# A change to a kernel

A Trainium2 kernel in raw Bass. Each change is traced through the code before it is run; then its result is given, and at the end why.

## The inputs

From the reference program:

~~~python
D_MODEL = 2048
BATCH = 1
SEQ = 256
DEPTH = 1
CHUNK = 64
Q_BLOCK = 128
HEAD_DIM = 128
D_MIX = D_MODEL
D_SB = D_MIX // 2
D_CH = D_MIX - D_SB
N_HEADS_SB = D_SB // HEAD_DIM
N_HEADS_CH = D_CH // HEAD_DIM
LEFT_CHUNKS = 8
BAND = LEFT_CHUNKS + 1
REL_CLIP = 256
N_REL = REL_CLIP + CHUNK
D_IN = 4 * D_SB + 4 * D_CH
NORM_EPS = 1e-6
NEG_BIG = -1e30
MLA_NOPE = 128
MLA_ROPE = 64
MLA_V = 128
MLA_HEADS = D_MODEL // MLA_V
MLA_Q_RANK = 768
MLA_KV_RANK = 512
MLA_QK = MLA_NOPE + MLA_ROPE
ROPE_THETA = 10000.0
SWA_HEAD_DIM = 64
SWA_HEADS = D_MODEL // SWA_HEAD_DIM
SWA_KV_HEADS = 4
SWA_GROUP = SWA_HEADS // SWA_KV_HEADS
WINDOW = 128
BLOCK = 128
REL_BUCKETS = 32
REL_MAX_DIST = 128
D_FF = 5632
CONV_WIDTH = 3
EPS = 1e-6
NEG = -1e30
MLA_IN = MLA_Q_RANK + MLA_KV_RANK + MLA_ROPE
SWA_Q = SWA_HEADS * SWA_HEAD_DIM
SWA_KV = SWA_KV_HEADS * SWA_HEAD_DIM
N_BRANCH = 2
IN_COLS = MLA_IN + SWA_Q + 2 * SWA_KV + N_BRANCH * D_MODEL
_drawn_inputs = setup_inputs
def setup_inputs(seed=0):
    out = dict(first_inputs(seed))
    for name, value in second_inputs(seed + 1).items():
        if name != "x":
            out[name + "_2"] = value
    return out
def setup_inputs(seed=0):
    import zlib
    import numpy as np
    out = dict(_drawn_inputs(seed))
    spreads = {}
    factors = {'norm_g': 6.122,
     'q_norm_g': 8.0,
     'k_norm_g': 8.0,
     'rel_bias': 8.0,
     'g_q_lat_2': 50.392,
     'g_kv_lat_2': 23.096,
     'sinks_2': 56.128,
     'conv_b_2': 200.0,
     'c_2': 3.509,
     'w_ada_2': 3.298,
     'b_ada_2': 8.0,
     'g_pre_mix_2': 8.0,
     'g_post_mix_2': 8.0,
     'w_in_2': 4.818,
     'w_uq_2': 5.144,
     'w_ukv_2': 4.839,
     'rel_bias_2': 44.38,
     'w_o_2': 4.82,
     'g_pre_ffn_2': 8.0,
     'g_post_ffn_2': 8.0,
     'w_up_2': 4.689,
     'conv_w_2': 4.679,
     'w_down_2': 4.686}
    for name, (base, spread) in spreads.items():
        noise = np.random.default_rng([zlib.crc32(name.encode()), seed]).standard_normal(out[name].shape)
        drawn = base * np.exp(spread * noise) if base else spread * noise
        out[name] = __import__('jax').numpy.asarray(drawn.astype(out[name].dtype))
    for name, factor in factors.items():
        out[name] = (out[name] * factor).astype(out[name].dtype)
    return out
~~~

## The kernel

This version passes the check below. Parts that the changes do not touch are left out, as marked.

~~~python
from contextlib import ExitStack, contextmanager
import numpy as np
import concourse.bass as bass
from concourse import mybir
F32 = mybir.dt.float32
F32R = mybir.dt.float32r
BF16 = mybir.dt.bfloat16
ALU = mybir.AluOpType
ACT = mybir.ActivationFunctionType
AX = mybir.AxisListType
ds = bass.ds
P = 128
SEQ = 256
ST = SEQ // P
D = 2048
KT = D // P
PANEL = 512
SLOTS = KT // 2
# ... lines 19 to 22 left out
HD = 128
N_A = N_B = 8
# ... lines 25 to 27 left out
MLA_H, ROPE, Q_RANK, KV_RANK = 16, 64, 768, 512
QT, VT = Q_RANK // P, KV_RANK // P
LAT = Q_RANK + KV_RANK + ROPE
# ... lines 31 to 37 left out
C_ADA, C_CONVB, C_CONVW = 128, 256, 384
PARAM_ROWS = [108, 96, FT * 2, FT * 2, FT * 2, FT * 2]
SH1, SC1, GT1, SH2, SC2, GT2 = range(6)
class Tally:
# ... lines 42 to 47 left out
        if self.i is not None and key in self.stride:
# ... lines 49 to 52 left out
    def ready(self, sem, k=1):
        return self._next(("ready", sem.name), k) + self.credits.get(sem.name, 0)
    def free(self, sem, k=1):
        return self._next(("free", sem.name), k)
    def skip(self, sem, k=1, what="ready"):
        self._next((what, sem.name), k)
    @contextmanager
    def loop(self, n, **strides):
        keys = {}
        for name, k in strides.items():
            what, sem = name.split("_", 1)
            keys[(what, sem)] = k
        before = dict(self.count)
        with self.eng.Fori(0, n) as i:
            self.i, self.stride = i, keys
            yield i
            self.i = None
        for key in {*self.count, *keys}:
            moved = self.count.get(key, 0) - before.get(key, 0)
            if moved != keys.get(key, 0):
                raise ValueError(f"{key}: moved {moved}, stride {keys.get(key, 0)}")
            self.count[key] = before.get(key, 0) + n * moved
def block_kernel(nc, x, norm_g, w_in, q_norm_g, k_norm_g, rel_bias, w_out, c_2, w_ada_2, b_ada_2,
# ... lines 76 to 79 left out
    with ctx:
        def sb(name, shape, dt=F32):
# ... lines 82 to 89 left out
        def sem(name):
            s = ctx.enter_context(nc.semaphore(name))
            semaphores[name] = s
            return s
# ... lines 94 to 98 left out
        latT_hi = sb("latT_hi", [P, QT + VT, SEQ], F32R)
        latT_lo = sb("latT_lo", [P, QT + VT, SEQ], F32R)
        ada_raw = sb("ada_raw", [P, 2, 1024])
        arena = sb("arena", [P, 19584])
        def rows(at, width):
            return arena[:, at:at + ST * width].rearrange("p (s n) -> p s n", s=ST)
        X = rows(0, D)
        QKV_B = rows(0, 3 * N_B * HD)
        QKV_A = rows(6144, 3 * N_A * HD)
# ... lines 108 to 110 left out
        Q = rows(0, MLA_H * (HD + ROPE))
        KV = rows(6144, MLA_H * 2 * HD)
        LATR = rows(6144, LAT)
        QS = rows(14336, SWA_H * SWA_D)
        KVS = rows(18432, 2 * SWA_G * SWA_D)
        KR = rows(19456, ROPE)
# ... lines 117 to 128 left out
        s_sb = sb("s_sb", [P, 2, 384])
        pT = sb("pT", [P, 2, 384])
# ... lines 131 to 137 stand in the diff
        minus1 = sb("minus1", [P, P])
        below = sb("below", [P, P])
# ... lines 140 to 146 left out
        stat = sb("stat", [P, 16])
# ... lines 148 to 157 left out
        PS = ctx.enter_context(nc.psum_tensor("PS", [P, 8, 512], F32))
        B_T, B_S0, B_S1, B_P, B_O = 2, 3, 4, 5, 7
        B_G = 6
        B_UP1 = 4
        B_Z = ((4, 3), (6, 5))
        table = qkT[0:BUCKETS + 1, 0:SWA_H]
        hot = pT[0:BUCKETS + 1, 0, 0:383]
        expanded = pT[0:SWA_H, 1, 0:383]
        conv_g = [s_sb[:, 0, 0:SEQ], pT[:, 0, 0:SEQ]]
        conv_u = [s_sb[:, 1, 0:SEQ], pT[:, 1, 0:SEQ]]
        halves = [[bias[:, 2 * SEQ * b + SEQ * k:2 * SEQ * b + SEQ * (k + 1)] for k in range(2)] for b in range(2)]
        diag = stage[:, :, :, :].rearrange("p a b n -> p (a b) n")
        full = s_sb[:, :, :].rearrange("p a b -> p (a b)")[:, 0:512]
# ... lines 171 to 176 left out
        acc_free = [sem("acc_free0"), sem("acc_free1")]
# ... lines 178 to 191 left out
        act_step, dve_step, pool_step = sem("act_step"), sem("dve_step"), sem("pool_step")
        var_ready, std_ready = sem("var_ready"), sem("std_ready")
        x2_ready = sem("x2_ready")
        rows_ready = sem("rows_ready")
# ... lines 196 to 204 left out
        sb_w_done, sb_o_ready, sb_o_done = sem("sb_w_done"), sem("sb_o_ready"), sem("sb_o_done")
        ada_cols, mod_ready = sem("ada_cols"), sem("mod_ready")
# ... lines 207 to 212 stand in the diff
        conv_a, conv_d, conv_s, y_done = sem("conv_a"), sem("conv_d"), sem("conv_s"), sem("y_done")
        y_hi, y_ready = sem("y_hi"), sem("y_ready")
        down_done, bank_squared, h_ready, fin_ready = (
            sem("down_done"), sem("bank_squared"), sem("h_ready"), sem("fin_ready"))
        def give(eng, *names):
            for name in names:
                eng.nop().then_inc(semaphores[name], credits[name])
# ... lines 220 to 223 left out
        DVE_PANEL = dict(ready_hi_ready=8)
        START_B = (1, 3)
# ... lines 226 to 233 left out
        def _(sp):
            T = Tally(sp, credits)
            n_raw, n_ada, n_bias = [0], [0], [0]
            def load(src, first=False):
# ... lines 238 to 242 left out
                if len(src.shape) == 3:
                    dst = dst.rearrange("p (k n) -> p k n", k=src.shape[1])
# ... lines 245 to 376 left out
        def _(pool):
# ... lines 378 to 381 left out
            for k, (dst, v) in enumerate(((ident, 0.0), (ident_b, 0.0), (tri, -1.0), (below, 1.0), (neg_b, NEG),
                                          (ones, 1.0), (minus1, -1.0), (zero_c, 0.0))):
                nc.gpsimd.memset(dst[:], v).then_inc(pool_step, 1)
            nc.gpsimd.memset(bias[:], NEG).then_inc(pool_step, 1)
            nc.gpsimd.memset(table, NEG).then_inc(pool_step, 1)
            pool.wait_ge(pool_step, 10)
            select(ident[:], ALU.not_equal, 0, 1, -1, 1.0).then_inc(pool_step, 1)
            select(ident_b[:], ALU.not_equal, 0, 1, -1, 1.0).then_inc(pool_step, 1)
            select(tri[:], ALU.is_ge, 0, 1, -1, 0.0).then_inc(pool_step, 1)
            select(below[:], ALU.is_gt, 0, -1, 1, 0.0).then_inc(pool_step, 1)
            select(neg_b[:], ALU.is_ge, 0, 1, -1, 0.0).then_inc(pool_step, 1)
            pool.wait_ge(pool_step, 15)
            nc.gpsimd.nop().then_inc(const_ready, 1)
# ... lines 395 to 399 left out
            def stage_sb(h):
                pool.wait_ge(sb_transposed, T.free(sb_transposed))
                nc.gpsimd.tensor_copy(stage[:, :, 0, :], QKV_A[:, :, ds(h * HD, HD)])
                nc.gpsimd.tensor_copy(stage[:, :, 1, :], QKV_A[:, :, ds(h * HD + N_A * HD, HD)])\
                    .then_inc(sb_staged, 1)
            pool.wait_ge(acc_free[1], credits["acc_free1"] + 9)
# ... lines 406 to 413 left out
            nc.gpsimd.memset(bias[:, 0:384], 0.0).then_inc(pool_step, 1)
            pool.wait_ge(pool_step, 16)
            select(bias[:, 0:P], ALU.is_ge, 0, 1, -1, NEG).then_inc(mask_ready, 1)
            select(bias[:, 2 * P:3 * P], ALU.is_ge, 0, 1, -1, NEG).then_inc(mask_ready, 1)
            def rope(dst, src, done):
                half = ROPE // 2
                nc.gpsimd.tensor_tensor(tmp_r[:, :, 0:half], src[:, :, half:ROPE], sinT[:, :, 0:half], ALU.mult)
                nc.gpsimd.tensor_tensor(tmp_r[:, :, half:ROPE], src[:, :, 0:half], sinT[:, :, half:ROPE], ALU.mult)
                nc.gpsimd.tensor_tensor(dst, src, cosT, ALU.mult).then_inc(pool_step, 1)
                pool.wait_ge(pool_step, T.ready(pool_step))
                nc.gpsimd.tensor_tensor(dst, dst, tmp_r, ALU.add).then_inc(done, 1)
            T.skip(pool_step, 16)
# ... lines 426 to 429 left out
            pool.wait_ge(rows_ready, 6)
            for s in range(ST):
                nc.gpsimd.dma_start(x1_dram[s * P:(s + 1) * P, :], X[:, s, :]).then_inc(x_saved, 16)
            pool.wait_ge(rope_landed, 32)
# ... lines 434 to 439 stand in the diff
                nc.gpsimd.tensor_copy(stage[:, :, 1, :], KV[:, :, ds(h * (2 * HD), HD)])
                rope(stage_r, Q[:, :, ds(h * (HD + ROPE) + HD, ROPE)], stage_full)
            pool.wait_ge(acc_free[1], credits["acc_free1"] + 16 + 4 + 4 + 6 + 1)
# ... lines 443 to 456 left out
            pool.wait_ge(acc_free[1], credits["acc_free1"] + 16 + 4 + 4 + 6 + 8 + 1)
# ... lines 458 to 479 left out
                nc.gpsimd.dma_start(X[:, s, :], x1_dram[s * P:(s + 1) * P, :]).then_inc(x_again, 16)
            pool.wait_ge(rows_T, 8 + 8 + 8 + 5 + 8)
# ... lines 482 to 488 stand in the diff
            T = Tally(act, credits)
            n = [0]
            def split():
                m = n[0]
                n[0] += 1
                act.wait_ge(landed[m % RING], T.ready(landed[m % RING], 16))
                act.wait_ge(chunk_used, T.free(chunk_used))
                nc.scalar.activation(w_hi[:, m % RING, :], raw[:, m % RING, :], ACT.Copy).then_inc(hi_ready, 1)
            give(act, "qkT_full", "pT_full", "sb_qkT", "sb_w_done")
# ... lines 498 to 504 stand in the diff
            def root(at, n=ST):
                act.wait_ge(std_ready, T.ready(std_ready))
                r = stat[:, 8 + at:8 + at + n]
                nc.scalar.activation(r, stat[:, at:at + n], ACT.Ln).then_inc(act_step, 1)
                act.wait_ge(act_step, T.ready(act_step))
                nc.scalar.activation(r, r, ACT.Exp, scale=-0.5).then_inc(var_ready, 1)
            def columns_hi(j, dst, gain=None, shift=None, banks=B_T):
                act.wait_ge(rows_T, T.ready(rows_T))
                bank = PS[:, banks + j % 4, :]
                if gain is None:
                    last = nc.scalar.activation(dst[:, 2 * j:2 * j + 2, :], bank.rearrange("p (k t) -> p k t", k=2),
                                                ACT.Copy)
                else:
                    for k in range(2):
                        last = nc.scalar.activation(dst[:, 2 * j + k, :], bank[:, SEQ * k:SEQ * (k + 1)],
                                                    ACT.Identity, bias=shift(2 * j + k), scale=gain(2 * j + k))
# ... lines 521 to 526 left out
            def after_T(kind, j=0):
                act.wait_ge(qk_transposed, T.ready(qk_transposed))
                act.wait_ge(scores_done, T.free(scores_done))
                if kind == "b":
                    nc.scalar.activation(qkT[:, 0:SEQ], PS[:, B_T, 0:SEQ], ACT.Copy, scale=col[:, C_QN:C_QN + 1])
# ... lines 532 to 538 stand in the diff
            def after_S(kind, i=None, j=None):
                act.wait_ge(nm_full, T.ready(nm_full))
# ... lines 541 to 544 left out
                for e in range(n):
# ... lines 546 to 548 left out
                    for t, (a, b) in enumerate(((0, P), (P, 384))):
                        last = nc.scalar.activation(s_sb[:, e, a:b], s_sb[:, e, a:b], ACT.Exp,
# ... lines 551 to 553 left out
            def after_P(kind):
                act.wait_ge(p_transposed, T.ready(p_transposed))
                act.wait_ge(o_ready, T.free(o_ready))
                for e in range(2 if kind == "swa" else 1):
                    last = nc.scalar.activation(pT[:, e, :], PS[:, B_P + e, 0:384], ACT.Copy)
                last.then_inc(pT_full, 1)
            def squares_b(p):
                for s in range(ST):
                    act.wait_ge(acc_free[s], T.ready(acc_free[s]))
                    for j in range(PANEL // HD):
                        nc.scalar.activation(full[:, 0:HD], QKV_B[:, s, ds(p * PANEL + j * HD, HD)], ACT.Square,
                                             accum_out=mean_b[:, s, ds(p * (PANEL // HD) + j, 1)]).then_inc(act_step, 1)
                        act.wait_ge(act_step, T.ready(act_step))
            def sb_T():
                act.wait_ge(sb_transposed, T.ready(sb_transposed))
                act.wait_ge(sb_zdone, T.free(sb_zdone))
                nc.scalar.activation(qkT[:, 0:SEQ], PS[:, B_T, 0:SEQ], ACT.Copy, scale=float(HD ** -0.5))
                nc.scalar.activation(qkT[:, SEQ:], PS[:, B_T, SEQ:], ACT.Copy).then_inc(sb_qkT, 1)
            def sb_Z(b):
                act.wait_ge(sb_zdone, T.ready(sb_zdone))
                act.wait_ge(sb_cum, T.free(sb_cum))
                for e, w in ((0, SEQ), (1, P)):
                    nc.scalar.activation(s_sb[:, e, 0:w], PS[:, B_Z[b][e], 0:w], ACT.Abs).then_inc(act_step, 1)
                act.wait_ge(act_step, T.ready(act_step, 2))
                for e, w in ((0, SEQ), (1, P)):
                    nc.scalar.activation(s_sb[:, e, 0:w], s_sb[:, e, 0:w], ACT.Exp, scale=-1.0).then_inc(act_step, 1)
                act.wait_ge(act_step, T.ready(act_step, 2))
                for e, w in ((0, SEQ), (1, P)):
                    last = nc.scalar.activation(s_sb[:, e, 0:w], s_sb[:, e, 0:w], ACT.Ln, bias=1.0)
                last.then_inc(sb_ln, 1)
            def sb_C(b):
                act.wait_ge(sb_cum, T.ready(sb_cum))
                act.wait_ge(sb_o_ready, T.free(sb_o_ready))
                nc.scalar.activation(pT[:, 0, 0:SEQ], PS[:, B_Z[b][0], 0:SEQ], ACT.Exp)
                nc.scalar.activation(pT[:, 1, 0:P], PS[:, B_Z[b][1], 0:P], ACT.Exp).then_inc(sb_w_done, 1)
            def products(s, chunks=SLOTS):
                if s == 0:
# ... lines 591 to 601 stand in the diff
                act.wait_ge(gates_used, T.free(gates_used))
                for s in range(ST):
                    products(s)
                    nc.scalar.activation(gates[:, s, :], PS[:, s, :], func).then_inc(acc_free[s], 1)
# ... lines 606 to 609 left out
            act.nop().then_inc(var_ready, 1)
            root(0)
            act.wait_ge(par_ready, 1)
            nc.scalar.activation(silu_c[:], col[:, C_C:C_C + KT], ACT.Exp, scale=-1.0).then_inc(silu_ready, 1)
            for _ in range(AHEAD):
# ... lines 615 to 622 left out
            act.nop().then_inc(sums_b_ready, 1)
# ... lines 624 to 628 left out
            nc.scalar.activation(inv_b[:], inv_b[:], ACT.Exp, scale=-0.5).then_inc(inv_b_ready, 1)
# ... lines 630 to 635 left out
            with T.loop(4, **GATED, ready_qk_transposed=2, free_scores_done=2,
                        ready_nm_full=2, ready_p_transposed=2, free_p_transposed=2, free_o_ready=2) as i:
                for slot in range(SLOTS):
                    split()
                    if slot - 3 in START_B:
                        after_P("b")
                    if slot - 2 in START_B:
                        after_S("b")
                    if slot in START_B:
                        after_T("b")
                copy_out(lambda s: QKV_A[:, s, ds(i * PANEL, PANEL)])
# ... lines 647 to 670 left out
            for s in range(ST):
                T.skip(acc_free[s], 12)
            def x1_squares(p):
                for s in range(ST):
                    act.wait_ge(acc_free[s], T.ready(acc_free[s]))
# ... lines 676 to 683 left out
            act.nop().then_inc(var_ready, 1)
            T.skip(acc_ready, 4)
            T.skip(chunk_used, 4 * SLOTS)
            root(0)
            act.wait_ge(mod_ready, T.ready(mod_ready, 3))
# ... lines 689 to 703 stand in the diff
                    for s in range(ST):
                        act.wait_ge(acc_free[s], 1 + 16 + 4 + 3)
                        square(LATR[:, s, 0:Q_RANK], squares[:, s:s + 1])
                        square(LATR[:, s, Q_RANK:Q_RANK + KV_RANK], squares[:, ST + s:ST + s + 1])
                    act.nop().then_inc(var_ready, 1)
                if slot == 1:
                    root(2, 2 * ST)
                if slot >= 3:
# ... lines 712 to 719 stand in the diff
                for half in range(2):
# ... lines 721 to 732 stand in the diff
            panel(("mla", 0))
            with T.loop(3, **SP_, **HEADS4) as i:
# ... lines 735 to 743 left out
            def mix_squares(p):
                for s in range(ST):
                    products(s)
                    square(PS[:, s, :], squares[:, ds(p + 4 * s, 1)])
                    act.nop().then_inc(gate_ready, 1)
            first_panel(aT_hi)
            nc.scalar.preload_act_table_set("natural_log_exp_and_others")
# ... lines 751 to 758 stand in the diff
                s, half = j // 2, j % 2
                act.wait_ge(x2_ready, j + 1)
                square(X[:, s, 1024 * half:1024 * (half + 1)], squares[:, 2 * s + half:2 * s + half + 1])
            act.nop().then_inc(var_ready, 1)
            root(2)
            act.wait_ge(mod_ready, T.ready(mod_ready, 4))
            def cross(b, bank, parts=(0, 1)):
                if b == 0 and 1 in parts:
                    act.wait_ge(chunk_used, T.ready(chunk_used, SLOTS))
                for k in parts:
                    last = nc.scalar.activation(halves[b][k], PS[:, bank + 2 * k, SEQ:2 * SEQ], ACT.Copy)
                last.then_inc(conv_b, 1)
            def taps(pair, b, summed=None):
                act.wait_ge(conv_sum, summed or T.ready(conv_sum))
                act.wait_ge(y_done, T.free(y_done))
                for k, (dst, tile) in enumerate(((conv_g[b], pair), (conv_u[b], pair + FT))):
                    last = nc.scalar.activation(dst, halves[b][k], ACT.Identity,
                                                bias=col[:, ds(tile + C_CONVB, 1)],
                                                scale=col[:, ds(tile + (C_CONVW + 2 * P), 1)])
# ... lines 778 to 781 left out
            def y_split(kt, slot):
                nc.scalar.activation(aT_hi[:, slot, :], YT[:, ds(kt, 1), :].rearrange("p a t -> p (a t)"),
                                     ACT.Copy).then_inc(y_hi, 1)
            def up_panel(before, odd, last=False):
                for slot in range(SLOTS):
# ... lines 787 to 789 left out
                    if slot < 2:
                        cross(slot, (0 if odd else B_UP1) + slot)
# ... lines 792 to 795 left out
                    if last and slot == 6:
                        act.wait_ge(spread_done, 3)
                        nc.scalar.activation(ADA_GT2, PS[:, 0:4, :].rearrange("p b n -> p (b n)"), ACT.Copy)\
                            .then_inc(g_copied, 1)
                    if last and slot == 7:
                        for b in range(2):
                            cross(b, B_UP1 + b, (0,))
            first_panel(aT_hi, lambda k: gains[:, 1, k:k + 1], lambda k: mod[:, SH2, k:k + 1], banks=B_UP1)
# ... lines 804 to 841 left out
        def _(dve):
            T = Tally(dve, credits)
            n = [0]
            def split():
                m = n[0]
                n[0] += 1
                dve.wait_ge(hi_ready, T.ready(hi_ready))
                nc.vector.tensor_tensor(w_lo[:, m % RING, :], raw[:, m % RING, :], w_hi[:, m % RING, :].bitcast(F32),
                                        ALU.subtract).then_inc(lo_ready, 1)
# ... lines 851 to 855 left out
            def products(s, chunks=SLOTS):
                if s == 0:
                    dve.wait_ge(acc_ready, T.ready(acc_ready))
                else:
                    dve.wait_ge(chunk_used, T.ready(chunk_used, chunks))
            def gated(s, squares=False):
                if squares:
                    dve.wait_ge(gate_ready, T.ready(gate_ready))
                else:
                    dve.wait_ge(acc_free[s], T.ready(acc_free[s]))
# ... lines 866 to 869 left out
            def copy_out(dst, chunks=SLOTS):
                for s in range(ST):
                    products(s, chunks)
                    d = dst(s)
                    nc.vector.tensor_copy(d, PS[:, s, 0:d.shape[-1]]).then_inc(acc_free[s], 1)
# ... lines 875 to 894 left out
            def mod_sums(part, bank):
                dve.wait_ge(ada_cols, T.ready(ada_cols))
                total = tmp_b[:, 0, :]
                link(nc.vector.tensor_reduce(total, PS[:, bank:bank + 4, :].rearrange("p b (k n) -> p (b k) n", k=4),
                                             AX.X, ALU.add))
                nc.vector.tensor_tensor(mod[:, part, :], total, col[:, C_ADA + KT * part:C_ADA + KT * (part + 1)],
                                        ALU.add).then_inc(mod_ready, 1)
                T.skip(mod_ready)
# ... lines 903 to 924 left out
            def diagonals(at, n=ST):
                for j in range(n):
                    last = nc.vector.tensor_scalar(diag[:, j, :], ident[:], stat[:, 8 + at + j:9 + at + j], None,
                                                   ALU.mult)
                last.then_inc(rows_ready, 2)
# ... lines 930 to 1014 left out
            def stage_b(h):
                dve.wait_ge(qk_transposed, T.free(qk_transposed))
                src = QKV_B[:, :, 0:2 * N_B * HD].rearrange("p s (k n) -> p s k n", k=2)[:, :, :, ds(h * HD, HD)]
                r = inv_b[:, :, :].rearrange("p s (k h) -> p s k h", k=2)[:, :, :, ds(h, 1)].to_broadcast([P, ST, 2, HD])
                nc.vector.tensor_tensor(stage[:], src, r, ALU.mult).then_inc(stage_full, 1)
            def sb_P(b):
                dve.wait_ge(sb_ln, T.ready(sb_ln))
                for e, w in ((0, SEQ), (1, P)):
                    last = nc.vector.scalar_tensor_tensor(out=s_sb[:, e, 0:w], in0=PS[:, B_Z[b][e], 0:w], scalar=0.0,
                                                          in1=s_sb[:, e, 0:w], op0=ALU.max, op1=ALU.add)
                link(last)
                for e in range(2):
                    last = nc.vector.tensor_tensor(s_sb[:, e, 0:P], s_sb[:, e, 0:P], below[:], ALU.mult)
                last.then_inc(sb_spdone, 1)
            def sb_out(h):
                dve.wait_ge(sb_o_ready, T.ready(sb_o_ready))
                nc.vector.tensor_copy(QKV_A[:, :, ds(h * HD, HD)],
                                      PS[:, B_O, 0:2 * HD].rearrange("p (t n) -> p t n", t=ST)).then_inc(sb_o_done, 1)
# ... lines 1033 to 1038 left out
            diagonals(0)
# ... lines 1040 to 1043 left out
            for _ in range(AHEAD):
# ... lines 1045 to 1050 left out
            def g1(slot, kt):
                if slot % 2 == 0:
                    ada(ADA_1, slot // 2, kt)
            def g1_slot(slot, kt):
                split()
                g1(slot, kt)
            def ada_piece(acc, p, slot, kt0):
                if slot % 2 == 0:
# ... lines 1059 to 1066 stand in the diff
            nc.vector.tensor_copy(expanded, PS[0:SWA_H, B_O - 1, 0:383]).then_inc(win_ready, 1)
            with T.loop(4, **G1) as i:
# ... lines 1069 to 1074 left out
            qkv_b(5)
            with T.loop(4, **DVE_PANEL, **ADA, free_qk_transposed=2, ready_dve_step=2, ready_scores_done=2,
# ... lines 1077 to 1082 stand in the diff
                        heads_out("b", b, lambda t, e: QKV_B[:, t, ds(i * (2 * HD) + b * HD, HD)])
                    if slot - 3 in START_B:
# ... lines 1085 to 1098 stand in the diff
                return lambda t, e: QS[:, t, ds(i * PANEL + (P * j + SWA_D * e), SWA_D)]
            def heads(slot, start, before):
# ... lines 1101 to 1106 left out
                if (h := due(slot, 1, start, before)) and h[0] != "sb":
                    softmax(h[0], float((HD + ROPE) ** -0.5 if h[0] == "mla" else SWA_D ** -0.5), h[1], h[2])
            for s in range(ST):
                T.skip(acc_free[s], 12)
# ... lines 1111 to 1118 stand in the diff
            OUTP = dict(**DP, **ADA)
            def add_out(c0):
                dve.wait_ge(x_again, 32)
                for s in range(ST):
                    products(s)
                    nc.vector.tensor_tensor(X[:, s, ds(c0, PANEL)], X[:, s, ds(c0, PANEL)], PS[:, s, :],
                                            ALU.add).then_inc(acc_free[s], 1)
            first_panel(lambda slot: ada_piece(ADA_SC2, 0, slot, 0), aT_lo, aT_hi)
# ... lines 1127 to 1141 stand in the diff
            diagonals(0)
            first_panel(lambda slot: ada_piece(ADA_SC2, 0, slot, 8), aT_lo, aT_hi, lambda k: gains[:, 0, k:k + 1],
# ... lines 1144 to 1148 left out
            for slot in range(SLOTS):
                split()
                ada_piece(ADA_SC2, 3, slot, 8)
                if slot == 0:
# ... lines 1153 to 1159 stand in the diff
            T.skip(chunk_used, 4 * SLOTS)
            dve.wait_ge(acc_zeroed, 3)
            for c in range(3):
                for k in range(QT):
                    split()
                    if c * QT + k < KT:
                        ada(ADA_SH2[0], (c * QT + k) % 2, (c * QT + k) // 2)
                if c == 1:
                    mod_sums(SC2, B_UP1)
# ... lines 1169 to 1182 stand in the diff
                    if acc is not None:
                        ada_piece(acc, p, slot, 0)
# ... lines 1185 to 1189 left out
            def qs_out(p):
                copy_out(lambda s: QS[:, s, ds(p * PANEL, PANEL)])
# ... lines 1192 to 1194 left out
            def QO(s, p):
                return Q[:, s, ds(p * (4 * (HD + ROPE)), 4 * (HD + ROPE))].rearrange("p (h n) -> p h n", h=4)[:, :, 0:HD]
# ... lines 1197 to 1202 left out
            for s in range(ST):
                T.skip(acc_free[s], 4 + 4 + 6 + 8 + 4)
# ... lines 1205 to 1228 left out
            nc.vector.nop().then_inc(rows_ready, 2)
            def o_slot(slot):
                ada_piece(ADA_SH2[1], 0, slot, 8)
                if slot in (3, 6):
                    half = slot // 6
                    cols = slice(1024 * half, 1024 * (half + 1))
                    dve.wait_ge(spread_done, half + 1)
# ... lines 1236 to 1238 left out
                    dve.wait_ge(g_read, half + 1)
                    link(nc.vector.tensor_tensor(G_MIX[:, cols], B_MIX[:, cols], G_MIX[:, cols], ALU.mult))
            def o_out(i):
                for s in range(ST):
                    gated(s, squares=True)
                    nc.vector.tensor_tensor(MIX[:, s, ds(i * PANEL, PANEL)], PS[:, s, :], G_MIX[:, ds(i * PANEL, PANEL)],
                                            ALU.mult).then_inc(acc_free[s], 1)
            dve.wait_ge(acc_zeroed, 5)
            first_panel(o_slot, aT_lo, aT_hi)
# ... lines 1248 to 1256 stand in the diff
                dve.wait_ge(acc_free[s], 1 + N_PANELS)
            dve.wait_ge(x_again, 64)
            for j in range(2 * ST):
                s, cols = j // 2, slice(1024 * (j % 2), 1024 * (j % 2 + 1))
                nc.vector.scalar_tensor_tensor(out=X[:, s, cols], in0=MIX[:, s, cols], scalar=stat[:, 8 + s:9 + s],
                                               in1=X[:, s, cols], op0=ALU.mult, op1=ALU.add).then_inc(x2_ready, 1)
            mod_columns(SH2)
            mean(2, [D], 2)
            inverse_rms(2)
            diagonals(2)
# ... lines 1267 to 1290 left out
            def up_panel(before, odd, kt=None, last=False):
                for slot in range(SLOTS):
# ... lines 1293 to 1296 left out
                    if last and slot == 7:
                        for b in range(2):
                            sums(b, B_UP1 + b, (0,))
# ... lines 1300 to 1383 left out
        def _(pe):
# ... lines 1385 to 1393 left out
            def chunk(slot, kts, a_hi=None, a_lo=None, width=PANEL, k0=0):
# ... lines 1395 to 1400 left out
                for s in range(ST):
                    if slot == 0:
                        pe.wait_ge(acc_free[s], T.free(acc_free[s]))
# ... lines 1404 to 1413 left out
            def transpose_group(j, src, scale=None, banks=B_T):
                for k in range(2):
                    for s in range(ST):
                        dst = PS[:, banks + j % 4, SEQ * k + P * s:SEQ * k + P * (s + 1)]
                        if scale is None:
                            tr = pe.transpose(dst, src(s, 2 * j + k), ident[:])
                        else:
                            tr = pe.matmul(dst, src(s, 2 * j + k), diag[:, scale(2 * j + k) + s, :], start=True,
                                           stop=True)
                tr.then_inc(rows_T, 1)
            def first_panel(src, scale=None, banks=B_T, step=None, need=lambda slot: slot + 1):
                step = step or (lambda slot: chunk(slot, KT))
                pe.wait_ge(rows_ready, T.ready(rows_ready, 2))
# ... lines 1427 to 1509 left out
            def sb_O(h):
# ... lines 1511 to 1515 left out
                pe.matmul(PS[:, B_O, HD:2 * HD], pT[:, 1, 0:P], v(1), start=False, stop=True).then_inc(sb_o_ready, 1)
# ... lines 1517 to 1524 left out
            pe.matmul(PS[0:SWA_H, B_O - 1, 0:383], table, hot, start=True, stop=True).then_inc(win_cols, 1)
# ... lines 1526 to 1545 left out
            def values(kind, i, j):
                if kind == "mla":
                    return lambda s: KV[:, s, ds(i * (8 * HD) + (2 * j + 1) * HD, HD)]
# ... lines 1549 to 1566 left out
            pe.wait_ge(acc_free[0], 1 + 16)
            pe.wait_ge(acc_free[1], 1 + 16)
            first_panel(lambda s, k: (QKV_A if k < 8 else QKV_B)[:, s, P * (k % 8):P * (k % 8 + 1)])
# ... lines 1570 to 1582 left out
            for slot in range(SLOTS):
                chunk(slot, KT, width=LAT - 2 * PANEL)
# ... lines 1585 to 1596 stand in the diff
                tr = pe.transpose(PS[0:ROPE, B_O, P * s:P * (s + 1)], stage_r[:, s, :], ident[:])
            tr.then_inc(kr_T, 1)
            pe.wait_ge(kr_ready, 1)
            pe.wait_ge(ada_done, credits["ada_done"] + 64 + 32)
            ada_transpose(ADA_SC2, B_UP1)
            for c in range(3):
                for kt in range(QT):
# ... lines 1604 to 1606 left out
                    for half in range(2):
                        for s in range(ST):
                            if kt == 0 and half == 0:
                                pe.wait_ge(acc_free[s], T.free(acc_free[s], 2 if c else 1))
                            cols = slice(PANEL * half, PANEL * (half + 1))
                            mm = three(PS[:, 2 * half + s, :], latT_hi[:, kt, s * P:(s + 1) * P],
                                       latT_lo[:, kt, s * P:(s + 1) * P], w_hi[:, m, cols], w_lo[:, m, cols],
                                       kt == 0, kt == QT - 1)
                            if kt == QT - 1 and (half, s) != (1, 1):
                                mm.then_inc(acc_ready, 1)
                    mm.then_inc(chunk_used, 1)
            for s in range(ST):
                T.skip(acc_free[s], 1, "free")
            pe.wait_ge(ada_done, credits["ada_done"] + 64 + 32 + 16)
            pe.wait_ge(mod_ready, 4)
            ada_transpose(ADA_SH2[0], B_UP1)
            with T.loop(4, ready_lo_ready=4, free_acc_free0=2, free_acc_free1=2) as i:
                for j in range(2):
                    for slot in range(2):
                        chunk(slot, VT, latT_hi, latT_lo, k0=QT)
# ... lines 1627 to 1671 left out
            pe.wait_ge(acc_free[0], 1 + N_PANELS)
            pe.wait_ge(acc_free[1], 1 + N_PANELS)
# ... lines 1674 to 1763 left out
~~~

## The check

Each version is built for the chip and then run in the instruction-level simulator with its race detector on. The run must end, and the outputs must be finite and agree with the reference within bounds. A version can fail by a data race, a semaphore race, a deadlock, NaN or inf, wrong values, a read of memory that it has not written, or a refusal by the build. The simulator fills memory that was never written with NaN and refuses most reads of bytes that still belong to an earlier tile. The race detector takes semaphore waits and drains, with what follows from them, as order. Queue order serves between TensorE's matmuls and transposes, except in the row-tile case below; on another engine it does not order a compute instruction's write after an earlier compute instruction's read, whatever the distance. It also counts as data races, when nothing orders them, two engines on one PSUM bank and 32-partition quadrant, reads included; two matmuls from different row tiles of one tiling mode into one bank and quadrant; and two Pool instructions in which different Q7 cores both read or both write the same 16 partitions, the cores being counted from each operand's start partition. A wait on an engine's compute instruction covers its earlier compute instructions. Most reads of SBUF or PSUM bytes last written under another tensor's name are refused, padding included.

## Change 1, to the kernel above

~~~diff
--- before.py
+++ after.py
@@ -131,7 +131,7 @@
         bias = sb("bias", [P, 1024])
         cosT, sinT, stage_r, tmp_r = [bias[:, P * j:P * (j + 1)].rearrange("p (s n) -> p s n", s=ST)
                                       for j in range(3, 7)]
-        krT, qrT = pT[0:ROPE, 1, 0:SEQ], s_sb[0:ROPE, 1, 0:SEQ]
+        krT, qrT = pT[:, 1, 0:SEQ], s_sb[:, 1, 0:SEQ]
         ident = sb("ident", [P, P])
         ident_b = sb("ident_b", [P, P], BF16)
         tri = sb("tri", [P, P])
@@ -207,6 +207,7 @@
         win_cols, win_ready, win_stored = sem("win_cols"), sem("win_ready"), sem("win_stored")
         x_saved = sem("x_saved")
         kr_staged, kr_T, kr_ready = sem("kr_staged"), sem("kr_T"), sem("kr_ready")
+        lat_inv = sem("lat_inv")
         acc_zeroed, row_landed, ffn_row_landed = sem("acc_zeroed"), sem("row_landed"), sem("ffn_row_landed")
         spread_done, g_read, g_copied = sem("spread_done"), sem("g_read"), sem("g_copied")
         conv_b, conv_sum = sem("conv_b"), sem("conv_sum")
@@ -434,6 +435,9 @@
             pool.wait_ge(acc_free[1], credits["acc_free1"] + 16 + 4 + 3)
             rope(stage_r, KR[:], kr_staged)
             pool.wait_ge(kr_T, 1)
+            for rope_T in (krT, qrT):
+                nc.gpsimd.memset(rope_T[ROPE:P, :], 0.0).then_inc(pool_step, 1)
+            pool.wait_ge(pool_step, T.ready(pool_step, 2))
             def stage_mla(h):
                 pool.wait_ge(qk_transposed, T.free(qk_transposed))
                 nc.gpsimd.tensor_copy(stage[:, :, 0, :], Q[:, :, ds(h * (HD + ROPE), HD)])
@@ -482,7 +486,7 @@
             nc.gpsimd.memset(ADA_GT2, 0.0).then_inc(acc_zeroed, 1)
             pool.wait_ge(acc_zeroed, 6)
             nc.gpsimd.dma_start(ADA_GT2[0:1, :], b_ada_2[:, GT2 * D:(GT2 + 1) * D]).then_inc(ffn_row_landed, 16)
-            pool.wait_ge(rows_ready, 12)
+            pool.wait_ge(rows_ready, 10)
             nc.gpsimd.dma_start(G_FFN, bass.AP(g_post_ffn_2.tensor, 0, [[0, P], [1, D]])).then_inc(ffn_row_landed, 16)
         @block.scalar
         def _(act):
@@ -498,7 +502,7 @@
             nc.scalar.preload_act_table_set("natural_log_exp_and_others")
             def square(src, total):
                 width = src.shape[-1]
-                dst = full[:, 0:width] if width <= PANEL else \
+                dst = s_sb[:, :, :].rearrange("p a b -> p (a b)")[:, 0:width] if width <= Q_RANK else \
                     PS[:, B_T:B_T + 4, :].rearrange("p b n -> p (b n)")[:, 0:width]
                 nc.scalar.activation(dst, src, ACT.Square, accum_out=total).then_inc(act_step, 1)
                 act.wait_ge(act_step, T.ready(act_step))
@@ -532,7 +536,7 @@
                     last = nc.scalar.activation(qkT[:, SEQ:], PS[:, B_T, SEQ:], ACT.Copy, scale=col[:, C_KN:C_KN + 1])
                 else:
                     if kind == "mla":
-                        nc.scalar.activation(qrT, PS[0:ROPE, B_S1, 0:SEQ], ACT.Copy)
+                        nc.scalar.activation(qrT[0:ROPE, :], PS[0:ROPE, B_S1, 0:SEQ], ACT.Copy)
                     w = SEQ if kind == "swa" and j else 2 * SEQ
                     last = nc.scalar.activation(qkT[:, 0:w], PS[:, B_T, 0:w], ACT.Copy)
                 last.then_inc(qkT_full, 1)
@@ -591,11 +595,12 @@
                     act.wait_ge(acc_ready, T.ready(acc_ready))
                 else:
                     act.wait_ge(chunk_used, T.ready(chunk_used, chunks))
-            def copy_out(dst, chunks=SLOTS):
+            def copy_out(dst, chunks=SLOTS, row_scale=None):
                 for s in range(ST):
                     products(s, chunks)
                     d = dst(s)
-                    nc.scalar.activation(d, PS[:, s, 0:d.shape[-1]], ACT.Copy).then_inc(acc_free[s], 1)
+                    nc.scalar.activation(d, PS[:, s, 0:d.shape[-1]], ACT.Copy,
+                                         scale=row_scale(s) if row_scale else 1.0).then_inc(acc_free[s], 1)
             def gate(func, gates=GATES[1]):
                 nc.scalar.activation(spare[:], zero_c[:], func).then_inc(act_step, 1)
                 act.wait_ge(act_step, T.ready(act_step))
@@ -689,15 +694,17 @@
             first_panel(aT_hi, lambda k: gains[:, 0, k:k + 1], lambda k: mod[:, SH1, k:k + 1])
             copy_out(lambda s: LATR[:, s, 0:PANEL])
             for slot in range(SLOTS):
+                if slot == SLOTS - 1:
+                    copy_out(lambda s: LATR[:, s, PANEL:2 * PANEL])
                 split()
-            copy_out(lambda s: LATR[:, s, PANEL:2 * PANEL])
-            for slot in range(SLOTS):
+            for slot in range(SLOTS - 1):
                 split()
             for s in range(ST):
                 products(s)
                 nc.scalar.activation(KR[:, s, :], PS[:, s, LAT - 2 * PANEL - ROPE:LAT - 2 * PANEL], ACT.Copy)
                 nc.scalar.activation(LATR[:, s, 2 * PANEL:LAT], PS[:, s, 0:LAT - 2 * PANEL], ACT.Copy)\
                     .then_inc(acc_free[s], 1)
+            split()
             for slot in range(SLOTS):
                 split()
                 if slot == 0:
@@ -712,8 +719,9 @@
                     columns_hi(slot - 3, latT_hi, lambda k: col[:, C_QLAT + k:C_QLAT + k + 1], lambda k: zero_c[:])
             copy_out(lambda s: KVS[:, s, :])
             act.wait_ge(kr_T, 1)
-            nc.scalar.activation(krT, PS[0:ROPE, B_O, 0:SEQ], ACT.Copy).then_inc(kr_ready, 1)
+            nc.scalar.activation(krT[0:ROPE, :], PS[0:ROPE, B_O, 0:SEQ], ACT.Copy).then_inc(kr_ready, 1)
             act.wait_ge(x_saved, 32)
+            act.wait_ge(lat_inv, 1)
             for c in range(3):
                 for _ in range(QT):
                     split()
@@ -721,12 +729,14 @@
                     for s in range(ST):
                         products(s if half else 0, QT)
                         nc.scalar.activation(Q[:, s, 1024 * c + PANEL * half:1024 * c + PANEL * (half + 1)],
-                                             PS[:, 2 * half + s, :], ACT.Copy).then_inc(acc_free[s], 1)
+                                             PS[:, 2 * half + s, :], ACT.Copy,
+                                             scale=stat[:, 10 + s:11 + s]).then_inc(acc_free[s], 1)
             with T.loop(4, **LANDED, free_chunk_used=4, ready_acc_ready=2, ready_chunk_used=4) as i:
                 for j in range(2):
                     split()
                     split()
-                    copy_out(lambda s: KV[:, s, ds(i * 1024 + PANEL * j, PANEL)], VT // 2)
+                    copy_out(lambda s: KV[:, s, ds(i * 1024 + PANEL * j, PANEL)], VT // 2,
+                             lambda s: stat[:, 12 + s:13 + s])
             nc.scalar.preload_act_table_set("natural_log_exp_and_others")
             HEADS4 = dict(ready_qk_transposed=4, free_scores_done=4, ready_nm_full=4, ready_p_transposed=4,
                           free_p_transposed=4, free_o_ready=4)
@@ -751,8 +761,9 @@
             mix_squares(0)
             with T.loop(3, **GATED, ready_act_step=2) as i:
                 for slot in range(SLOTS):
-                    split()
-                mix_squares(i + 1)
+                    if slot == SLOTS - 1:
+                        mix_squares(i + 1)
+                    split()
             act.nop().then_inc(var_ready, 1)
             root(0)
             for j in range(2 * ST):
@@ -1059,8 +1070,9 @@
                     ada(acc, slot // 2 % 2, p * 2 + (kt0 + slot // 4))
             def qkv_b(p):
                 for slot in range(SLOTS):
+                    if slot == SLOTS - 1:
+                        copy_out(lambda s: QKV_B[:, s, ds(p * PANEL, PANEL)])
                     g1_slot(slot, p)
-                copy_out(lambda s: QKV_B[:, s, ds(p * PANEL, PANEL)])
             first_panel(lambda slot: g1(slot, 0), aT_lo, aT_hi, lambda k: col[:, C_NORM + k:C_NORM + k + 1])
             copy_out(lambda s: QKV_B[:, s, 0:PANEL])
             dve.wait_ge(win_cols, 1)
@@ -1077,6 +1089,8 @@
                         free_p_transposed=2, ready_bias_landed0=32, ready_bias_landed1=32, ready_s_read=2,
                         ready_bias_used=2, ready_p_done=2, ready_o_ready=2) as i:
                 for slot in range(SLOTS):
+                    if slot + 1 in START_B:
+                        stage_b(i * 2 + START_B.index(slot + 1))
                     g1_slot(slot, i + 6)
                     if slot - 4 in START_B:
                         b = START_B.index(slot - 4)
@@ -1085,14 +1099,13 @@
                         weigh("b", START_B.index(slot - 3))
                     if slot - 1 in START_B:
                         softmax("b", float(HD ** -0.5), j=START_B.index(slot - 1))
-                    if slot + 1 in START_B:
-                        stage_b(i * 2 + START_B.index(slot + 1))
             T.skip(acc_ready, 4)
             T.skip(chunk_used, 4 * SLOTS)
             with T.loop(2, **G1) as i:
                 for slot in range(SLOTS):
+                    if slot == SLOTS - 1:
+                        copy_out(lambda s: QKV_A[:, s, ds(i * PANEL + 2048, PANEL)])
                     g1_slot(slot, i + 10)
-                copy_out(lambda s: QKV_A[:, s, ds(i * PANEL + 2048, PANEL)])
             def out_of(kind, i, j):
                 if kind == "mla":
                     return lambda t, e: Q[:, t, ds(i * (4 * (HD + ROPE)) + j * (HD + ROPE), HD)]
@@ -1111,8 +1124,9 @@
             for p, (start, before) in enumerate(((("sb", 0), None), (("sb", 1), ("sb", 0)), (None, ("sb", 1)),
                                                  (None, None))):
                 for slot in range(SLOTS):
-                    g1_slot(slot, p + 12)
+                    split()
                     heads(slot, start, before)
+                    g1(slot, p + 12)
                 gate_out(lambda s: (QKV_B if p < 2 else QKV_A)[:, s, ds(p % 2 * PANEL, PANEL)])
             dve.wait_ge(gates_used, credits["gates_used"] + 4)
             nc.vector.nop().then_inc(rows_ready, 2)
@@ -1127,15 +1141,17 @@
             add_out(0)
             mod_sums(SH1, B_T)
             for slot in range(SLOTS):
+                if slot == SLOTS - 1:
+                    add_out(PANEL)
                 split()
                 ada_piece(ADA_SC2, 1, slot, 0)
-            add_out(PANEL)
             mod_sums(SC1, B_T)
             with T.loop(2, **OUTP) as i:
                 for slot in range(SLOTS):
+                    if slot == SLOTS - 1:
+                        add_out((i + 2) * PANEL)
                     split()
                     ada_piece(ADA_SC2, i + 2, slot, 0)
-                add_out((i + 2) * PANEL)
             gain(0, C_PREMIX, SC1)
             mean(0, [D], 4)
             inverse_rms(0)
@@ -1153,7 +1169,7 @@
                     mean(2, [Q_RANK, KV_RANK])
                 if slot == 1:
                     inverse_rms(2, 2 * ST)
-                    diagonals(2, 2 * ST)
+                    nc.vector.nop().then_inc(lat_inv, 1)
                 if slot >= 3:
                     columns_lo(slot - 3, latT_lo, latT_hi, lambda k: col[:, C_QLAT + k:C_QLAT + k + 1])
             T.skip(acc_ready, 4)
@@ -1169,14 +1185,16 @@
                     gain(1, C_PREFFN, SC2)
             T.skip(acc_ready, 3 * 3 + 8)
             T.skip(chunk_used, 3 * QT + 8 * VT // 2)
-            with T.loop(4, ready_hi_ready=4) as i:
+            for _ in range(4):
+                split()
+            mod_sums(SH2, B_UP1)
+            with T.loop(3, ready_hi_ready=4) as i:
                 for _ in range(4):
                     split()
             for t in range(ST):
                 nc.vector.tensor_scalar(minus_sink[:, t, :], sink[:], -1.0, None, ALU.mult)
             dve.wait_ge(mask_ready, 2)
             HEADS4 = dict(ready_scores_done=4, free_p_transposed=4, ready_s_read=4, ready_p_done=4, ready_o_ready=4)
-            mod_sums(SH2, B_UP1)
             def panel(p, start, before, out, acc=None):
                 for slot in range(SLOTS):
                     split()
@@ -1248,9 +1266,10 @@
             o_out(0)
             with T.loop(3, **OUTP, ready_gate_ready=2) as i:
                 for slot in range(SLOTS):
+                    if slot == SLOTS - 1:
+                        o_out(i + 1)
                     split()
                     ada_piece(ADA_SH2[1], i + 1, slot, 8)
-                o_out(i + 1)
             mean(0, [D], 4)
             inverse_rms(0)
             for s in range(ST):
@@ -1585,12 +1604,10 @@
             base = T.ready(aT_ready, 5) - 5
             for slot in range(SLOTS):
                 chunk(slot, KT)
-                if slot == 2:
-                    pe.wait_ge(rows_ready, T.ready(rows_ready, 2))
                 if 2 <= slot < 7:
                     if slot == 6:
                         pe.wait_ge(aT_ready, base + 1)
-                    transpose_group(slot - 2, lambda s, k: LATR[:, s, P * k:P * (k + 1)], lambda k: 0 if k < QT else ST)
+                    transpose_group(slot - 2, lambda s, k: LATR[:, s, P * k:P * (k + 1)])
             pe.wait_ge(aT_ready, base + 5)
             pe.wait_ge(kr_staged, 1)
             for s in range(ST):
~~~

### Trace

1. Hunks in order.
- `krT`, `qrT` become 128-partition views of `pT[:,1,0:256]` and `s_sb[:,1,0:256]`.
- New semaphore `lat_inv`.
- Pool memsets partitions 64..127 of both, +2 on `pool_step`, then waits.
- Pool `rows_ready` wait 12 -> 10.
- `square` writes widths up to 768 into `s_sb`, not PSUM.
- The ACT copies into `qrT`/`krT` are sliced to `0:ROPE`.
- `copy_out` takes `row_scale`; Q and KV evacuations scale by `stat[10+s]`, `stat[12+s]`.
- ACT LAT copies and `mix_squares` move before the last split of a panel.
- DVE `qkv_b`, `QKV_A`, `add_out`, `o_out` move likewise; `stage_b` moves before `g1_slot`; `g1` moves after `heads`.
- `diagonals(2, 2*ST)` becomes a nop on `lat_inv`.
- `mod_sums(SH2)` moves after the first four KV splits.
- PE drops its `rows_ready` wait and transposes LATR unscaled.

2. Zero rows: who writes partitions 64..127 before PE reads them? The scores matmul is left out; if it takes the whole view, K is 128. Pool writes 0.0 to both upper halves and waits. Then `rope(stage_r, ..., stage_full)` feeds PE's transposes, ACT's `qkT_full` and the scores. That chain puts the memsets before any head's matmul, and 0 times 0 adds nothing.

3. Counts: `T.skip(pool_step, 16)`, then the KR rope waits for 17. The two memsets make 19, which `T.ready(pool_step, 2)` waits for. Later ropes continue at 20 through the same Tally. Only Pool increments appear in the printed lines.

4. Q7 cores: a memset starting at partition 64 uses core 0 for 64..79, while a start-0 instruction uses core 4. The Trainium skill's GPSIMD page says consecutive Pool instructions are no barrier between cores. Before the memsets, `pool.wait_ge(kr_T, 1)` follows PE's wait on `kr_staged`, incremented by the last rope instruction, so all earlier Pool work is covered. After them, the wait for 19 precedes the start-0 `tensor_copy`. The two memsets use the same cores as each other. Ordered on both sides.

5. Does another engine touch those bytes at memset time? ACT's LATR squares now write `s_sb` flat 0:768, which is `s_sb[:,0,:]` and `s_sb[:,1,:]`. Each waits on `act_step`. Then come `columns_hi`, DVE's `columns_lo`, `aT_ready` base+5, PE's KR transposes and `kr_T`. So the squares precede the memsets. After `kr_T` ACT writes only `krT[0:ROPE]`, disjoint partitions, until heads.

6. Do MLA heads dirty the zeros? `after_P` uses `e` in range 1 for "mla", so `pT[:,1]` stays. The `n` of `after_S` is left out. SWA work would overwrite `krT` already in its old 64 rows, so it cannot lie between MLA heads. No printed line writes `s_sb[:,1]` in that phase. `mix_squares` comes later.

7. `rows_ready`: `diagonals(0)` 2, nop 4, `diagonals(0)` 6 (Pool's x1 save waits for 6), formerly lat 8, nop 10, `diagonals(2)` 12. Without lat the last two are 8 and 10. Pool's new 10 is the last one. PE's Tally loses the matching call, so its later `first_panel` waits become 8 and 10. Consistent.

8. PE transposes without the old wait: is LATR complete? At slot 0 of the KVS panel PE waits `T.free(acc_free[s])` for both s. That panel reuses PS banks 0 and 1, so it needs the 23 earlier releases plus the credit: 24, the value ACT itself waits for (`1 + 16 + 4 + 3`). The 24th unit is on the write `LATR[:, s, 2*PANEL:LAT]`, and earlier ACT writes are covered. Slot 2 follows. Closed.

9. PSUM banks 2..5 at slot 2: the 768-wide square no longer writes there, which removes the reason for the old wait. The last readers are the columns of the LAT `first_panel`. With `need=slot+1`, PE's slot 7 there needed all eight `aT_ready`, after both column readers. Reuse of bank 2 by j=4 keeps `base + 1`. No collision seen.

10. Algebra: the latents carry only the gain; the row factor commutes through the matmul. `root(2, 2*ST)` fills `stat[10:14]`: q for s=0,1 at 10,11 and kv at 12,13, matching the old scale 0 or ST. Output partitions are tokens of tile s, so a [P,1] scale fits. Copy with an AP scale already appears as `scale=col[:, C_QN:C_QN + 1]`. KR stays unscaled, as before.

11. `lat_inv` hangs on a nop. The skill's PSUM page warns that a nop's increment is no completion signal. Is a `stat` write in flight? `inverse_rms` is left out. However, `diagonals` reads `stat[:, 8+at+j]` directly after it without a wait, while DVE dependencies elsewhere go through `link`. So its result must be complete when it returns; at minimum it consumes ACT's `var_ready`. ACT waits for `lat_inv` 1 before the first Q copy, and DVE gives it at slot 1 of KVS. No printed line rewrites `stat[10:14]` before the KV loop ends.

12. Hoisted copies: can `copy_out` before split 7 block PE's slot 7? Both engines issue `range(AHEAD)` splits first, so before iteration 7 a panel has 7+AHEAD splits. PE needs 8, met for AHEAD at least 1; the value itself is left out. Ready and free counts of `chunk_used` are separate keys, and loop totals are unchanged. `g1` and `ada_piece` act only on even slots, so nothing for slot 7 moves across the copy.

13. `mix_squares(i+1)` and `o_out(i+1)` both move. DVE waits for `gate_ready` from ACT; ACT waits for PE slot 7, whose splits are done. No cycle. `full` is rewritten only after an `act_step` wait.

14. `stage_b` at slots 0 and 2: at slot 2 it needs head 0 transposed, PE work of slot 1, whose chunk is split. `inv_b` must be waited for before the loop: the shown body had no such wait for its own slot 0 either. It reads Q and K columns below 2048; panel 5 writes 2560:3072. `heads_out` writes other heads' columns.

15. `g1` after `heads`: could SP stall on an ada buffer while heads wait? Heads at slot s need PE's chunk s, and DVE's split at slot s is already at s+AHEAD, as is ACT's. No later load is needed, so no cycle forms.

16. `mod_sums(SH2, B_UP1)` early: PE transposes into banks 4..7 before its KV loop, and that loop's chunks use banks 0 and 1. DVE waits `ada_cols`. The reuse of `tmp_b` is ordered through `mod_ready` 4 and PE. PE's requirements, `ada_done` and Q evacuations, need only the c loops. Splits stay 4 + 3*4 = 16, and `m % RING` is preserved because the old four-split loop already required RING to divide 4.

17. The riskiest new accesses are the partition-64 memsets, closed by `kr_T` and the `pool_step` wait for 19, and PE's LATR reads, closed by `acc_free` 24. What remains is in left-out lines: the body of `inverse_rms`, AHEAD, and any fixed waits on `rows_ready` or `pool_step`. The printed lines show no fault; the forecast is a pass.

Verdict before the run: it passes the check (chance of passing: 82 in 100).

### Result

The version passed the check. It also gave the right result on a Trainium2 chip.

## Why change 1 passed

A near version failed with a data race:

~~~text
PsumBankConflict: PSUM bank conflict (core 0): PE WRITE(PS) and the earlier Activation WRITE(PS) both use PSUM bank 2, partitions 0-31, and nothing orders them: the earlier instruction is Activation instruction #426 and engine PE is only synchronized with Activation instructions through #424.
Prior Instruction I-3196 : ACT Activation wait:S[acc_free0]>=24 out=[dt.float32@PS_set+1024:[[4096, 128], [1, 768]], dt.float32@squares_set:[[8, 128], [1, 1]]] in=[dt.float32@arena_set+6144:[[19584, 128], [1, 768]], 0, 1, 0] func=ActivationFunctionType.Square  update:S[act_step]++1
[cut]
~~~

From that version to this one:

~~~diff
--- before.py
+++ after.py
@@ -503,5 +503,5 @@
             def square(src, total):
                 width = src.shape[-1]
-                dst = full[:, 0:width] if width <= PANEL else \
+                dst = s_sb[:, :, :].rearrange("p a b -> p (a b)")[:, 0:width] if width <= Q_RANK else \
                     PS[:, B_T:B_T + 4, :].rearrange("p b n -> p (b n)")[:, 0:width]
                 nc.scalar.activation(dst, src, ACT.Square, accum_out=total).then_inc(act_step, 1)
~~~

The place most easily broken is PSUM bank 2 in the KVS panel. At slot 2 PE runs `transpose_group(slot - 2, ...)`, whose first destination is bank `B_T` = 2. The change deletes `pe.wait_ge(rows_ready, T.ready(rows_ready, 2))`. Before the change, that wait protected the bank: ACT's squares led to `var_ready`, then through `root` to DVE's `diagonals(2, 2*ST)` and `rows_ready`. Now DVE signals only `lat_inv`, for which ACT waits, not PE.

PE's wait for `acc_free` at 24 covers the LATR copies but not the squares, which ACT issues after its own wait for 24.

`square` keeps this right: `if width <= Q_RANK` sends the 768-wide result to `s_sb`, exactly 2 x 384 = 768 values per partition, so these squares write no PSUM.

The near version differs only in that line. Its width 768 exceeds `PANEL` = 512 and goes to `PS` from element 1024 = 2 x 512, bank 2. The message names that `Square`, input `[1, 768]`, as Activation #426, with PE synchronized through #424. PE's instruction is not named; it is likely the first LATR transpose.

The deciding rule, that two engines may not use one bank and quadrant unordered, comes from the stated check, the message and the Trainium skill's PSUM page. The simulator flagged the near version; no chip run of it is shown.

The trace in hindsight. Step 9 decided it: "The 768-wide square no longer writes there, which removes the reason for the old wait." The near version confirms it. Step 8's 23 releases plus a credit of 1 give 24, the value ACT waits for. Step 7 recounts as 2, 4, 6, 8, 10.

One sentence of step 6 is false as written: "No printed line writes `s_sb[:,1]` in that phase." The MLA branch of `after_T` copies into `qrT[0:ROPE, :]`, which is `s_sb[0:ROPE, 1, 0:SEQ]`. Partitions 64..127 are not touched by that copy, so the zeros stay. 

Step 17 ranked other accesses as riskiest, though step 9 had closed this one. Step 11 (`inverse_rms`), step 12 (`AHEAD`), step 14 (the wait for `inv_b`), and parts of steps 2, 6 and 9 rested on left-out lines. The simulator pass settles those doubts for the checker's order; the right result on the chip shows correct values there, not every possible timing.

To carry over. When a wait is removed because its data is no longer needed, list what else it ordered, scratch outputs in PSUM banks that the waiting engine writes next included, and find for each a new destination or another wait.
